# A change to a kernel

A Trainium2 kernel in raw Bass. Each change is traced through the code before it is run; then its result is given, and at the end why.

## The inputs

From the reference program:

~~~python
D_MODEL = 2048
BATCH = 1
SEQ = 256
DEPTH = 1
MIX_WIDTH = D_MODEL
POOL_WIDTH = MIX_WIDTH // 2
POOL_WINDOWS = (2, 4, 8, 16)
POOL_GROUP = POOL_WIDTH // len(POOL_WINDOWS)
ATTN_WIDTH = MIX_WIDTH - POOL_WIDTH
HEAD_DIM = 128
N_HEADS = ATTN_WIDTH // HEAD_DIM
DILATED_PATTERNS = ((128, 1), (512, 4), (2048, 16))
MAX_WINDOW = max(w for w, _ in DILATED_PATTERNS)
Q_BLOCK = 128
IN_WIDTH = POOL_WIDTH + 3 * ATTN_WIDTH
D_FF = 4 * D_MODEL
NORM_EPS = 1e-6
N_MEM = 256
D_MIX = D_MODEL
D_DELTA = D_MIX // 2
D_CONV = D_MIX - D_DELTA
DN_HEADS = 8
DN_HEAD_DIM = D_DELTA // DN_HEADS
DN_CONV_W = 4
DN_CHUNK = 64
CF_CONV_W = 31
XA_HEADS = 4
XA_HEAD_DIM = D_MODEL // XA_HEADS
D_FF_2 = 4 * D_MODEL
EPS = 1e-6
D_IN = 4 * D_DELTA + 2 * DN_HEADS + 2 * D_CONV
_drawn_inputs = setup_inputs
def setup_inputs(seed=0):
    out = dict(first_inputs(seed))
    for name, value in second_inputs(seed + 1).items():
        if name != "x":
            out[name + "_2"] = value
    return out
def setup_inputs(seed=0):
    import zlib
    import numpy as np
    out = dict(_drawn_inputs(seed))
    spreads = {}
    factors = {'norm_mix_g_2': 3.596,
     'dn_norm_g_2': 8.0,
     'cf_dw_b_2': 3.221,
     'cf_ln_g_2': 20.3,
     'cf_ln_b_2': 23.556,
     'norm_xa_g_2': 8.0,
     'norm_mem_g_2': 8.0,
     'norm_mlp_g_2': 12.62,
     'norm_final_g_2': 22.649}
    for name, (base, spread) in spreads.items():
        noise = np.random.default_rng([zlib.crc32(name.encode()), seed]).standard_normal(out[name].shape)
        drawn = base * np.exp(spread * noise) if base else spread * noise
        out[name] = __import__('jax').numpy.asarray(drawn.astype(out[name].dtype))
    for name, factor in factors.items():
        out[name] = (out[name] * factor).astype(out[name].dtype)
    return out
~~~

## The kernel

This version passes the check below. Parts that the changes do not touch are left out, as marked.

~~~python
from contextlib import ExitStack
import numpy as np
import concourse.bass as bass
from concourse import mybir
F32 = mybir.dt.float32
F32R = mybir.dt.float32r
ACT = mybir.ActivationFunctionType
ALU = mybir.AluOpType
AX_X = mybir.AxisListType.X
P = 128
T = 256
TT = T // P
D = 2048
KT = D // P
FF = 4 * D
HALF = FF // 2
HK = HALF // P
EPS = 1e-6
COLS = 1024
BANK = 512
STEP = 2
# ... lines 22 to 24 left out
SIDE = 32
HEADS = 8
HD = 128
CHUNK = 64
# ... lines 29 to 33 left out
XHEADS = 4
XHD = D // XHEADS
XDT = XHD // P
# ... lines 37 to 42 left out
    same = (i[:, None] // CHUNK) == (i[None, :] // CHUNK)
# ... lines 44 to 72 left out
        self.eng, self.sem, self.n = eng, sem, 0
# ... lines 74 to 78 left out
def build(nc, x, mem, vectors, squares, alibi, pool_avg, w_in, pool_w, pool_scale, w_out, w_up, w_down,
          final_g, w_in2, a_log, dt_bias, w_out2, wq, wk, wv, wo, w1, w2, final_g2, out):
    ctx = ExitStack()
    with ctx:
        def sem(name):
            return ctx.enter_context(nc.semaphore(name))
# ... lines 85 to 87 left out
        def at(name, shape, where, dtype=F32):
            return nc.alloc_sbuf_tensor_at(name, shape, dtype, offset=base + int(where * KB))
        X = at("residual", [P, TT, D], 0)
        HHI = at("stationary_hi", [P, KT, T], 16, F32R)
        HLO = at("stationary_lo", [P, KT, T], 32, F32R)
# ... lines 93 to 151 left out
        rden = small("rden", [P, 2, 2])
# ... lines 153 to 175 left out
        XT = units_at("inverse_t", 3)
# ... lines 177 to 180 left out
        KBG = at("k_beta_decayed", [P, TT, HEADS, HD], slot(0))
        U = at("u", [P, TT, HEADS, HD], slot(5))
        WT = at("w_t", [P, HEADS, T], slot(7))
# ... lines 184 to 220 left out
        KV = at("kv", [P, 4, TT, COLS], slot(1))
        V_0, K_0, K_1, V_1 = (KV[:, n] for n in range(4))
        KXT = at("kx_t", [P, KT, T], slot(8))
        QX = at("qx", [P, TT, D], slot(5))
        QXT = at("qx_t", [P, KT, T], slot(2))
        PX = at("probs", [P, 2, TT, T], slot(7))
        PXT = at("xprobs_t", [P, 2, TT, T], slot(7) + 4)
        ps = ctx.enter_context(nc.psum_tensor("ps", [P, 8, BANK], F32))
# ... lines 229 to 264 left out
        ht_hi = sem("ht_hi")
        ht_lo = sem("ht_lo")
# ... lines 267 to 346 left out
        c_sq_summed = sem("c_sq_summed")
        c_var = sem("c_var")
        c_rstd = sem("c_rstd")
        c_diag = sem("c_diag")
        c_spread = sem("c_spread")
        uw_done = sem("uw_done")
        uw_ready = sem("uw_ready")
        state_ready = sem("state_ready")
        sd_ready = sem("sd_ready")
        ws_done = sem("ws_done")
        vn_ready = sem("vn_ready")
        qs_ready = sem("qs_ready")
# ... lines 359 to 369 left out
        kx_ready = sem("kx_ready")
        xscored = sem("xscored")
        xmax = sem("xmax")
# ... lines 373 to 380 stand in the diff
        S_MLP, P_MLP = S_OUT + 2 * PS, P_OUT + 2
        HALF_STEPS = 4 * PS + 2 * (HK // STEP)
        HALF_PASSES = 6
# ... lines 384 to 396 left out
        (H_IN, H_OUT, H_MLP, H_IN2, H_MEM, H_OUT2, H_XQ, H_XO, H_MLP2) = range(9)
# ... lines 398 to 429 left out
        def wait_used(eng, name):
# ... lines 431 to 444 left out
            else:
                h, half = name
                eng.wait_ge(ht_hi, KT * h + KT // 2 * (half + 1))
                eng.wait_ge(ht_lo, KT * h + KT // 2 * (half + 1))
# ... lines 449 to 472 left out
            tokens = [i for i in ALL if i not in BY_POOL.get(name, ())]
            move(eng, name, tokens, hidden_landed, moved(name)[0] - 64 * len(tokens))
        def move_by_pool(eng, name):
# ... lines 476 to 482 stand in the diff
        def gain(k):
            return VEC[:, k // P, k % P:k % P + 1]
        def rstd_of(n, t):
# ... lines 486 to 500 left out
        def _(sp):
# ... lines 502 to 507 left out
            def load_pass(s0, w, c0, first=0, behind=None, move=None):
                for k in range(PS):
                    load(s0 + k, blocks(w)[(first + k) % PS, :, :, c0:c0 + COLS])
                    if k == behind:
                        move()
            def load_x(n, first, end):
                cols = slice(first * P, end * P)
                sp.dma_start(X[:, :, cols], x.rearrange("(t p) d -> p t d", p=P)[:, :, cols]).then_inc(x_landed[n], 16)
            def load_mlp(m, s0, p_m, h, up, down):
                rows = down.rearrange("(h s j p) n -> h s p j n", h=2, j=STEP, p=P)
                for half in range(2):
                    h0, p0, q0 = s0 + half * HALF_STEPS, p_m + half * HALF_PASSES, 8 * m + 4 * half
                    for p in range(4):
                        c0 = half * HALF + p * COLS
                        for k in range(PS):
                            load(h0 + p * PS + k, blocks(up)[k, :, :, c0:c0 + COLS])
# ... lines 524 to 527 left out
                    for d in range(2):
                        for k in range(HK // STEP):
                            load(h0 + 4 * PS + d * (HK // STEP) + k, rows[half, k, :, :, d * COLS:(d + 1) * COLS])
# ... lines 531 to 586 left out
        def _(pool):
# ... lines 588 to 596 left out
            def root(n, width, power=None, times=None):
                cols = slice(TT * n, TT * n + TT)
# ... lines 599 to 648 left out
            move_by_pool(pool, "mm0")
            move_by_pool(pool, "mm1")
            move_by_pool(pool, "gl")
            pool.wait_ge(ht_hi, KT * (H_MEM + 1))
            pool.wait_ge(ht_lo, KT * (H_MEM + 1))
            pool.memset(CIN31[:, :, 0:DW - 1], 0.0).then_inc(pad31_ready, 1)
            pool.wait_ge(uw_done, 2)
            pool.wait_ge(exps_ready, 1)
            for n in range(1, T // CHUNK - 1):
                pool.wait_ge(state_ready, n)
                pool.tensor_tensor(SD[:], ST[:], egl[:, n, :].unsqueeze(2).broadcast_to([P, HEADS, HD]), ALU.mult).then_inc(sd_ready, 1)
            pool.wait_ge(osq_ready, 1)
            own.mark(pool.tensor_scalar(osum[:], osum[:], 1.0 / HD, EPS, ALU.mult, ALU.add))
# ... lines 662 to 681 left out
            for t in range(TT):
                col = slice(TT * N_F2 + t, TT * N_F2 + t + 1)
# ... lines 684 to 693 left out
        def _(pe):
# ... lines 695 to 702 left out
            def turn8(src, half, group):
                turn_tiles(src, KT // 2 * half, KT // 2 * (half + 1), group)
# ... lines 705 to 711 left out
            def stationary(h, k=KT):
                pe.wait_ge(ht_hi, KT * h + k)
                pe.wait_ge(ht_lo, KT * h + k)
# ... lines 715 to 741 left out
            def as_it_comes(s, t):
                for j in range(STEP):
                    k = STEP * s + j
                    xh = HHI[:, k, t * P:(t + 1) * P]
                    xl = HLO[:, k, t * P:(t + 1) * P]
                    if t == 0:
                        pe.wait_ge(ht_hi, k + 1)
# ... lines 749 to 754 left out
                    if t == 0:
                        pe.wait_ge(ht_lo, k + 1)
# ... lines 757 to 795 left out
            def mlp(m, s_m, p_m, h):
                pe.wait_ge(ht_lo, KT * h + KT // 2)
# ... lines 798 to 822 left out
            def during_wq_in(k, j):
# ... lines 824 to 826 left out
                elif (k, j) == (6, 0):
                    pe.wait_ge(ht_lo, KT * H_IN + KT)
# ... lines 829 to 831 left out
                elif (k, j) == (2, 0):
                    pe.wait_ge(x_landed[0], 32)
                    pe.wait_ge(ht_lo, KT * H_IN + KT // 2)
# ... lines 835 to 912 left out
            pe.wait_ge(ht_lo, KT * H_OUT + KT // 2)
# ... lines 914 to 928 left out
            def during_q(k, j):
                if (k, j) == (PS - 2, 0):
                    stationary(H_IN2)
                    pe.wait_ge(ba_split, 2)
                    for f in range(KT):
                        if f:
                            pe.matmul(ps[0:NBA, 4, 0:T], BAW[:, f, 0:NBA], HLO[:, f, :], start=False, stop=False)
                        last = pe.matmul(ps[0:2 * NBA, 4, 0:T], BAW[:, f, :], HHI[:, f, :], start=f == 0, stop=f == KT - 1)
                        if f == 0:
                            pe.matmul(ps[0:NBA, 4, 0:T], BAW[:, f, 0:NBA], HLO[:, f, :], start=False, stop=False)
# ... lines 939 to 944 left out
            def during_k(k, j):
                if (k, j) == (5, 0):
# ... lines 947 to 952 left out
                    for n in range(T // CHUNK):
                        r = CHUNK * (n % 2)
                        last = pe.matmul(ps[:, n % 2, 32 + n // 2 * HEADS:32 + (n // 2 + 1) * HEADS], ONES[r:r + CHUNK, :],
                                         gate[r:r + CHUNK, n // 2, :], start=True, stop=True)
# ... lines 957 to 966 left out
            def during_ga(k, j):
# ... lines 968 to 986 left out
                elif k == 6:
                    pe.wait_ge(qk2_ready, 3)
                    for n in range(U16):
                        for r in (0, CHUNK):
                            u = (n + r // CHUNK * HEADS) % U16
                            t, h = u // HEADS, u % HEADS
                            tokens = slice(t * P + r, t * P + r + CHUNK)
                            last = pe.matmul(ps[r:r + CHUNK, 4 + u // 4, (u % 4) * P:(u % 4 + 1) * P],
# ... lines 995 to 1010 left out
            def during_wk0(k, j):
                if j:
                    return
                if k == 4:
                    pe.wait_ge(v_ready, 1)
                    for u in range(U16):
                        t, h = u // HEADS, u % HEADS
                        last = pe.matmul(ps[:, 4 + u // 4, (u % 4) * P:(u % 4 + 1) * P], XT[:, u, :], VTOK[:, t, h * HD:(h + 1) * HD], start=True, stop=True)
                    last.then_inc(uw_done, 1)
# ... lines 1020 to 1029 stand in the diff
                    return
                n = k // 2
                t, r = n // 2, CHUNK * (n % 2)
                rows = slice(r, r + CHUNK)
                if k == 0:
                    return
                if k % 2 == 0:
# ... lines 1037 to 1040 left out
                    other = slice(CHUNK - r, P - r)
                    for h in range(HEADS):
                        tokens = slice(t * P + r, t * P + r + CHUNK)
                        pe.matmul(ps[rows, 4 + h // 4, (h % 4) * P:(h % 4 + 1) * P], WT[:, h, tokens], ST[:, h, :], start=True, stop=True)
                        last = pe.matmul(ps[other, 6 + h // 4, (h % 4) * P:(h % 4 + 1) * P], QT2[:, h, tokens], ST[:, h, :], start=True, stop=True)
                    last.then_inc(ws_done, 1)
                else:
                    pe.wait_ge(kdec_ready, 1)
                    if n == 0:
                        pe.wait_ge(uw_ready, 2)
# ... lines 1051 to 1053 left out
                    if n + 1 < T // CHUNK:
                        for h in range(HEADS):
                            last = pe.matmul(ps[:, 4 + h // 4, (h % 4) * P:(h % 4 + 1) * P], KTOK[rows, t, h * HD:(h + 1) * HD], U[rows, t, h, :], start=True, stop=True)
# ... lines 1057 to 1061 left out
            def during_wv1(k, j):
                if (k, j) == (6, 0):
                    left(P_KV + 2)
                    pe.wait_ge(o_final, TT)
                    turn8(lambda k, t: O[:, t, k, :], 0, 1)
# ... lines 1067 to 1083 left out
            pe.wait_ge(ht_lo, KT * H_IN2 + KT // 2)
# ... lines 1085 to 1103 left out
            pe.wait_ge(ht_lo, KT * H_OUT2 + KT // 2)
            gemm_pass(S_OUT2, P_OUT2, during_out0, H_OUT2)
            gemm_pass(S_OUT2 + PS, P_OUT2 + 1)
            pe.wait_ge(ht_lo, KT * H_XQ + KT // 2)
            gemm_pass(S_Q, P_Q, None, H_XQ)
            def xscores(h, b0):
                for q in range(TT):
                    for d in range(XDT):
                        last = pe.matmul(ps[:, b0 + h % 2, q * T:(q + 1) * T], QXT[:, XDT * h + d, q * P:(q + 1) * P],
# ... lines 1113 to 1133 stand in the diff
                    left(P_Q)
                    turn_rows(lambda c, t: QX[:, t, c * P:(c + 1) * P], 1, kx_turned)
                elif k == 3:
# ... lines 1137 to 1145 left out
            def during_wo0(k, j):
                if (k, j) == (0, 1):
                    left(P_Q + 1)
                    turn_rows(lambda c, t: QX[:, t, COLS + c * P:COLS + (c + 1) * P], 0, kx_turned)
# ... lines 1150 to 1153 left out
                elif (k, j) == (2, 0):
                    xturn(2, 0)
                    xturn(3, 0)
# ... lines 1157 to 1162 stand in the diff
            gemm_pass(S_O + PS, P_O + 1)
            mlp(1, S_MLP2, P_MLP2, H_MLP2)
            last_two_steps(S_END - 2)
        @block.scalar
        def _(act):
            own = Own(act, act_own)
            def split_next(s):
# ... lines 1170 to 1175 left out
                act.activation(WHI[:, s % NSPLIT], RAW[:, s % NRAW], ACT.Copy).then_inc(hi_ready, 1)
# ... lines 1177 to 1179 left out
            def split_turned(h, g, half, group):
                split_tiles(h, g, KT // 2 * half, KT // 2 * (half + 1), group)
            def split_tiles(h, g, first, end, group):
                for k in range(first, end):
                    act.wait_ge(turned, TURNED[h] + k // 2 + 1)
                    v = ps[:, 4 * group + (k % 8) // 2, (k % 2) * T:(k % 2 + 1) * T]
                    if g is None:
                        act.activation(HHI[:, k, :], v, ACT.Copy).then_inc(ht_hi, 1)
                    else:
                        act.activation(HHI[:, k, :], v, ACT.Copy, scale=gain(g(k))).then_inc(ht_hi, 1)
            def split_blocks(h, g0, half):
                wait_landed(act, (h, half))
                for m in range(KT // 2):
                    k = KT // 2 * half + m
                    act.activation(HHI[:, k, :].rearrange("p (j r) -> p j r", r=SIDE),
                                   blocks_of((h, half))[1][:, :, :, m, :].rearrange("p t i r -> p (t i) r"), ACT.Copy, scale=gain(g0 + k)).then_inc(ht_hi, 1)
            def left(s_end, p, t, dst, func=ACT.Copy, norm=None):
# ... lines 1197 to 1209 left out
            def mlp(m, s_m, p_m, norm, h, g_of):
                for half in range(2):
                    s0, p0, q0 = s_m + half * HALF_STEPS, p_m + half * HALF_PASSES, 8 * m + 4 * half
                    def hidden_hi(p):
                        act.wait_ge(hidden_squared, q0 + p + 1)
                        for t in range(TT):
                            act.activation(AHI[:, 8 * p:8 * p + 8, t * P:(t + 1) * P].rearrange("p m (i r) -> p m i r", r=SIDE),
                                           RS[:, t].rearrange("p i m r -> p m i r"), ACT.Copy).then_inc(at_hi, 1)
# ... lines 1218 to 1239 left out
            def turned_probs(h):
# ... lines 1241 to 1244 left out
                act.activation(PT1[:, s, :], ps[:, 2 + s, 0:NS], ACT.Copy).then_inc(pt_ready, 1)
            act.dma_start(X[:, :, 0:T], x.rearrange("(t p) d -> p t d", p=P)[:, :, 0:T]).then_inc(x_landed[0], 16)
            act.wait_ge(halves_ready, 1)
            act.activation(table_warm[:], halves[:, 0:1], ACT.Copy)
            act.wait_ge(vec_ready, 1)
            split_tiles(H_IN, lambda k: G_IN + k, 0, STEP, 1)
            act.wait_ge(first_landed, 16)
            act.activation(WHI[:, 0, 0], RAW[:, 0, 0], ACT.Copy).then_inc(first_hi, 1)
            act.wait_ge(raw_landed[0], 16)
            act.activation(WHI[:, 0, 1], RAW[:, 0, 1], ACT.Copy).then_inc(hi_ready, 1)
            split_tiles(H_IN, lambda k: G_IN + k, STEP, 2 * STEP, 1)
            for n in range(4):
                for k in range(PS):
# ... lines 1258 to 1268 left out
                    elif n in (1, 2) and k == 5:
                        wait_landed(act, ("aq", "ak")[n - 1])
                        act.activation((QT, KTT)[n - 1][:].rearrange("p h (j r) -> p h j r", r=SIDE),
                                       RS_U[:].rearrange("p t i m r -> p m (t i) r"), ACT.Copy).then_inc((qt_ready, kt_ready)[n - 1], 1)
# ... lines 1273 to 1287 left out
            for n in range(2):
                for k in range(PS):
                    if n > 0 or k >= AHEAD:
                        split_next(S_OUT + n * PS + k)
                    if (n, k) == (0, 2):
                        act.wait_ge(pooled, 1)
                        act.activation(DT[:].rearrange("p h t -> p (h t)"), ps[:, 4:8, :].rearrange("p b n -> p (b n)"), ACT.Copy).then_inc(pooled_ready, 1)
# ... lines 1295 to 1306 left out
            act.activation(BAW[:, :, 0:NBA], BARAW[:], ACT.Copy).then_inc(ba_split, 1)
            flat_low = ps[:, 0:4, :].rearrange("p b n -> p (b n)")
            flat_high = ps[:, 4:8, :].rearrange("p b n -> p (b n)")
            def conv_load(n):
# ... lines 1311 to 1314 left out
                act.activation(CIN[:, :, CONV - 1:].rearrange("p c (j r) -> p c j r", r=SIDE), RS[:].rearrange("p t i m r -> p m (t i) r"), ACT.Copy).then_inc(cin_ready, 1)
# ... lines 1316 to 1318 left out
            def back_store(n, dst):
                wait_landed(act, ("bq", None, "bv")[n])
                act.activation(dst[:, 0, :].rearrange("p (h i c) -> p h i c", h=HEADS, c=SIDE),
                               (RS_BQ, None, RS_BV)[n][:, :, 0].rearrange("p i h c -> p h i c"), ACT.Copy).then_inc(sec0, 1)
            def conv_store(dst, group):
                act.wait_ge(conv_back, 1)
                act.activation(dst[:, 0, :], ps[:, 4 * group:4 * group + 2, :].rearrange("p b n -> p (b n)"), ACT.Copy).then_inc(sec0, 1)
# ... lines 1326 to 1341 left out
            for k in range(PS):
# ... lines 1343 to 1354 left out
                elif k == 5:
                    act.wait_ge(gate_summed, 1)
                    act.activation(egl[:].rearrange("p (t b) h -> p b t h", b=2), ps[:, 0:2, 32:48].rearrange("p b (t h) -> p b t h", h=HEADS), ACT.Exp)
                    act.activation(gcs[:].rearrange("p t h -> p (t h)"), ps[:, 0, 0:U16], ACT.Copy).then_inc(gcs_ready, 1)
# ... lines 1359 to 1365 left out
            for k in range(PS):
# ... lines 1367 to 1371 left out
                elif k in (4, 5):
                    if k == 4:
                        act.wait_ge(rows_ready, 1)
                        act.activation(GROWS[0:U16, :], ps[0:U16, 4, 0:P], ACT.Copy).then_inc(diag_ready, 1)
# ... lines 1376 to 1394 left out
            for k in range(PS):
# ... lines 1396 to 1399 left out
                if k in (2, 3, 4):
                    act.wait_ge(qk2_turned, k - 1)
                    dst = (QT2, KT2[:], KBT)[k - 2]
                    act.activation(dst.rearrange("p h t -> p (h t)"), flat_high, ACT.Copy).then_inc(qk2_ready, 1)
# ... lines 1404 to 1408 left out
            def split_memory(n):
                for k in MEMORY_TILES[n]:
# ... lines 1411 to 1413 left out
                    act.activation(HHI[:, k, :].rearrange("p (j r) -> p j r", r=SIDE), RS_M[2 * k // KT][:, :, :, k % (KT // 2), :].rearrange("p t i r -> p (t i) r"),
                                   ACT.Copy, scale=gain(G_MEM + k)).then_inc(ht_hi, 1)
            for k in range(PS):
# ... lines 1417 to 1419 left out
                elif k == LEVELS:
                    act.wait_ge(w_done, k - 1)
                    act.wait_ge(xw_done, k - 2)
                    act.activation(WL[:], of_level(4), ACT.Copy).then_inc(inv_a, 1)
                    act.wait_ge(inv_done, 1)
                    act.wait_ge(inv_b, 1)
                    for r in (0, CHUNK):
                        rows, cols = slice(r, r + SIDE), slice(r + SIDE, r + CHUNK)
                        last = act.activation(XT[rows, 0:PAIRS, cols], of_level(6)[rows],
                                              ACT.Copy, scale=-1.0)
                    last.then_inc(inv_a, 1)
                split_memory(k)
            for k in range(PS):
# ... lines 1433 to 1438 left out
                elif k == 2:
                    wait_landed(act, "gl")
                    act.wait_ge(pad31_ready, 1)
                    act.activation(CIN31[:, :, DW - 1:].rearrange("p c (j r) -> p c j r", r=SIDE), RS_U[:].rearrange("p t i m r -> p m (t i) r"), ACT.Copy).then_inc(c31_in, 1)
                elif k == 3:
                    act.wait_ge(c31_in, 1)
                    act.wait_ge(bke_ready, 1)
                    for t in range(TT):
                        for h in range(HEADS):
                            last = act.activation(KBG[:, t, h, :], KTOK[:, t, h * HD:(h + 1) * HD], ACT.Copy, scale=bke[:, t, h:h + 1])
                    last.then_inc(kbg_ready, 1)
                elif k == 4:
                    act.wait_ge(uw_done, 1)
                    act.activation(U[:].rearrange("p t h d -> p (t h d)"), flat_high, ACT.Copy).then_inc(uw_ready, 1)
                elif k == 5:
                    act.wait_ge(uw_done, 2)
                    act.activation(WT[:].rearrange("p h t -> p (h t)"), flat_high, ACT.Copy).then_inc(uw_ready, 1)
                elif k == 6:
                    act.wait_ge(kbg_ready, 1)
                    act.wait_ge(exps_ready, 1)
                    for t in range(TT):
                        for h in range(HEADS):
                            v = KTOK[:, t, h * HD:(h + 1) * HD]
                            last = act.activation(v, v, ACT.Copy, scale=kd[:, t, h:h + 1])
                    last.then_inc(kdec_ready, 1)
            for k in range(PS):
# ... lines 1465 to 1468 left out
                if k == 1:
                    act.wait_ge(state_done, 1)
                    act.activation(ST[:], ps[:, 4:6, :].rearrange("p b (h d) -> p (b h) d", d=HD), ACT.Copy).then_inc(state_ready, 1)
                elif k == 3:
                    act.wait_ge(attn_done, 1)
                    act.activation(O[0:CHUNK, 0], ps[0:CHUNK, 6:8, :].rearrange("p b (h d) -> p (b h) d", d=HD), ACT.Copy).then_inc(qs_ready, 1)
                elif k % 2 == 0 and k:
                    n = k // 2
                    t, rows = n // 2, slice(CHUNK * (n % 2), CHUNK * (n % 2) + CHUNK)
                    other = slice(CHUNK - rows.start, P - rows.start)
                    act.wait_ge(ws_done, n)
                    act.activation(O[rows, t], ps[other, 6:8, :].rearrange("p b (h d) -> p (b h) d", d=HD), ACT.Copy).then_inc(qs_ready, 1)
            for k in range(PS):
# ... lines 1482 to 1494 left out
                if k in (5, 6):
                    t = k - 5
                    for h in range(HEADS):
                        u = t * HEADS + h
                        last = act.activation(O[:, t, h, :], O[:, t, h, :], ACT.Copy, scale=orst[:, u:u + 1])
                    last.then_inc(o_final, 1)
            for k in range(PS):
                split_next(S_KV + 3 * PS + k)
                if k == 0:
                    for t in range(TT):
                        left(S_KV + 3 * PS, P_KV + 2, t, V_0[:, t, :])
                elif k == 6:
                    split_turned(H_OUT2, lambda k: G_DN, 0, 1)
            for k in range(PS):
                split_next(S_OUT2 + k)
                if k == 0:
                    left(S_OUT2, P_KV + 3, 0, V_1[:, 0, :])
# ... lines 1512 to 1515 left out
                elif k in (3, 4):
                    act.wait_ge(c_final, k - 2)
                    for c in range(4 * k - 12, 4 * k - 8):
                        act.activation(CS[:, c, :], COUT31[:, c, :], ACT.Silu, scale=dw_vec(1, c), bias=dw_vec(2, c)).then_inc(cs_ready, 1)
                        act.wait_ge(cs_ready, c + 1)
                        act.activation(HHI[:, HEADS + c, :], CS[:, c, :], ACT.Copy).then_inc(ht_hi, 1)
            for k in range(PS):
                split_next(S_OUT2 + PS + k)
                if k in (1, 3):
                    n = (k - 1) // 2
                    wait_landed(act, ("xk0", "xk1")[n])
                    act.activation(KXT[:, 8 * n:8 * n + 8, :].rearrange("p h (j r) -> p h j r", r=SIDE),
                                   (RS_XQ, RS_U)[n][:].rearrange("p t i m r -> p m (t i) r"), ACT.Copy).then_inc(kx_ready, 1)
                elif k == 6:
                    split_blocks(H_XQ, G_XQ, 0)
            def xprobs_of(h, b0):
                s = h % 2
                act.wait_ge(xmax, h + 1)
                if h >= 2:
                    act.wait_ge(xturned, h - 1)
                for q in range(TT):
# ... lines 1537 to 1552 stand in the diff
                    split_next(S_Q + n * PS + k)
                    if (n, k) == (0, 1):
                        act.wait_ge(out1, P_OUT2 + 2)
# ... lines 1556 to 1558 left out
                    elif (n, k) == (1, 0):
                        left(S_Q + PS, P_Q, 0, QX[:, 0, 0:COLS], norm=N_XQ)
                    elif (n, k) == (1, 2):
                        act.wait_ge(kx_turned, 1)
                        act.activation(QXT[:, 0:8, :].rearrange("p k t -> p (k t)"), flat_high, ACT.Copy).then_inc(kx_ready, 1)
                    elif (n, k) == (1, 4):
                        xprobs_of(0, 4)
                        xprobs_of(1, 4)
# ... lines 1567 to 1577 stand in the diff
                for k in range(PS):
                    if n > 0 or k >= AHEAD:
                        split_next(S_O + n * PS + k)
                    if (n, k) == (0, 1):
                        xprobs_of(2, 0)
                        xprobs_of(3, 0)
                    elif (n, k) == (0, 2):
# ... lines 1585 to 1592 stand in the diff
            mlp(1, S_MLP2, P_MLP2, N_MLP2, H_MLP2, G_MLP2)
            def square_last(t, c):
                act.wait_ge(last_added, 2 * t + c + 1)
                act.activation(ps[:, 2 * t + c, :], X[:, t, COLS + c * BANK:COLS + (c + 1) * BANK], ACT.Square,
                               accum_out=ss_last[:, t, c:c + 1]).then_inc(last_sq, 1)
            def scale_early(t, c):
# ... lines 1599 to 1601 left out
                act.activation(v, v, ACT.Copy, scale=rstd_of(N_F2, t)).then_inc(early_final, 1)
# ... lines 1603 to 1613 left out
        def _(dve):
            own = Own(dve, dve_own)
            def split_next(s):
# ... lines 1617 to 1620 left out
                dve.tensor_tensor(WLO[:, s % NRAW], RAW[:, s % NRAW], WHI[:, s % NSPLIT].bitcast(F32), ALU.subtract).then_inc(lo_ready, 1)
            def split_turned(h, g, half, group):
                split_tiles(h, g, KT // 2 * half, KT // 2 * (half + 1), group)
            def split_tiles(h, g, first, end, group):
                for k in range(first, end):
                    dve.wait_ge(ht_hi, KT * h + k // 2 * 2 + 2)
                    v = ps[:, 4 * group + (k % 8) // 2, (k % 2) * T:(k % 2 + 1) * T]
                    if g is None:
                        dve.tensor_tensor(HLO[:, k, :], v, HHI[:, k, :].bitcast(F32), ALU.subtract).then_inc(ht_lo, 1)
                    else:
                        dve.scalar_tensor_tensor(HLO[:, k, :], v, gain(g(k)), HHI[:, k, :].bitcast(F32), ALU.mult, ALU.subtract).then_inc(ht_lo, 1)
            def turn(name, rows, p):
                if name in RT_AFTER:
                    wait_landed(dve, RT_AFTER[name])
                for t, o in enumerate((out0, out1)):
                    dve.wait_ge(o, p + 1)
                    dve.transpose(blocks_of(name)[0][:, t, :].rearrange("p (g m r) -> p g m r", g=P // SIDE, r=SIDE),
                                  rows[:, t, :].rearrange("p (m g r) -> p g m r", g=P // SIDE, r=SIDE)).then_inc(blocks_turned, 1)
# ... lines 1639 to 1647 left out
            def split_blocks(h, g0, half):
                for m in range(KT // 2):
                    k = KT // 2 * half + m
                    dve.wait_ge(ht_hi, KT * h + k // 2 * 2 + 2)
                    dve.scalar_tensor_tensor(HLO[:, k, :].rearrange("p (j r) -> p j r", r=SIDE),
                                             blocks_of((h, half))[1][:, :, :, m, :].rearrange("p t i r -> p (t i) r"), gain(g0 + k),
                                             HHI[:, k, :].bitcast(F32).rearrange("p (j r) -> p j r", r=SIDE),
                                             ALU.mult, ALU.subtract).then_inc(ht_lo, 1)
# ... lines 1656 to 1663 left out
            def add_residual(s_end, p, c0):
                for t, o in enumerate((out0, out1)):
# ... lines 1666 to 1670 left out
                    v = X[:, t, c0:c0 + COLS]
# ... lines 1672 to 1675 left out
            def add_scaled(s_end, p, c0, norm):
                dve.wait_ge(rstd_ready, norm + 1)
                for t, o in enumerate((out0, out1)):
# ... lines 1679 to 1683 left out
                    v = X[:, t, c0:c0 + COLS]
# ... lines 1685 to 1688 left out
            def mlp(m, s_m, p_m, norm, h, g_of):
                for half in range(2):
# ... lines 1691 to 1706 left out
                    def hidden_lo(p):
                        for t in range(TT):
                            dve.wait_ge(at_hi, TT * (q0 + p) + t + 1)
                            tiles = slice(8 * p, 8 * p + 8), slice(t * P, (t + 1) * P)
                            dve.tensor_tensor(ALO[:, tiles[0], tiles[1]].rearrange("p m (i r) -> p m i r", r=SIDE),
                                              RS[:, t].rearrange("p i m r -> p m i r"),
                                              AHI[:, tiles[0], tiles[1]].bitcast(F32).rearrange("p m (i r) -> p m i r", r=SIDE), ALU.subtract).then_inc(at_lo, 1)
# ... lines 1714 to 1776 left out
            dve.tensor_tensor(WLO[:, 0, 0], RAW[:, 0, 0], WHI[:, 0, 0].bitcast(F32), ALU.subtract).then_inc(first_lo, 1)
            dve.wait_ge(hi_ready, 1)
            dve.tensor_tensor(WLO[:, 0, 1], RAW[:, 0, 1], WHI[:, 0, 1].bitcast(F32), ALU.subtract).then_inc(lo_ready, 1)
# ... lines 1780 to 1834 left out
            dve.tensor_tensor(BAW[:, :, NBA:], BARAW[:], BAW[:, :, 0:NBA].bitcast(F32), ALU.subtract).then_inc(ba_split, 1)
# ... lines 1836 to 1938 left out
            for k in range(PS):
# ... lines 1940 to 1950 left out
                elif 3 <= k < 3 + CONV:
                    if k == 6:
                        dve.wait_ge(gcs_ready, 1)
                        dve.tensor_tensor(kd[:].rearrange("p t h -> p (t h)"), ps[:, 0, 16:16 + U16], gcs[:].rearrange("p t h -> p (t h)"), ALU.subtract).then_inc(kd_sub, 1)
# ... lines 1955 to 1986 left out
            for k in range(PS):
# ... lines 1988 to 2008 left out
                elif k in (6, 7):
# ... lines 2010 to 2013 left out
                    dve.tensor_tensor(dst[:].rearrange("p u (b c) -> p u b c", c=CHUNK), grams.unsqueeze(2).broadcast_to([P, U16, 2, CHUNK]),
                                      DEC[:].rearrange("p u (b c) -> p u b c", c=CHUNK), ALU.mult).then_inc(gram_ready, 1)
                    if k == 7:
# ... lines 2017 to 2021 left out
                        for g in range(P // SIDE):
                            rows = slice(g * SIDE, (g + 1) * SIDE)
# ... lines 2024 to 2028 left out
            def split_memory(n):
                for k in MEMORY_TILES[n]:
                    dve.wait_ge(ht_hi, KT * H_MEM + k // 2 * 2 + 2)
                    dve.wait_ge(w_used, S_IN2 + 5 * PS + k // STEP + 1)
                    dve.scalar_tensor_tensor(HLO[:, k, :].rearrange("p (j r) -> p j r", r=SIDE),
                                             RS_M[2 * k // KT][:, :, :, k % (KT // 2), :].rearrange("p t i r -> p (t i) r"), gain(G_MEM + k),
                                             HHI[:, k, :].bitcast(F32).rearrange("p (j r) -> p j r", r=SIDE), ALU.mult, ALU.subtract).then_inc(ht_lo, 1)
            for k in range(PS):
# ... lines 2037 to 2043 left out
                elif k <= LEVELS:
# ... lines 2045 to 2051 left out
                    else:
                        dve.wait_ge(xn_ready, k - 1)
                        at_diagonal(XT[:, 0:PAIRS, :], XPT).then_inc(inv_b, 1)
# ... lines 2055 to 2066 left out
                elif k == LEVELS:
                    dve.wait_ge(inv_done, 1)
                    own.wait()
                    for r in (0, CHUNK):
                        rows, cols = slice(r, r + SIDE), slice(r + SIDE, r + CHUNK)
# ... lines 2072 to 2095 left out
            for k in range(PS):
                split_next(S_KV + PS + k)
                n = k // 2
                t, r = n // 2, CHUNK * (n % 2)
                rows = slice(r, r + CHUNK)
                if k == 0:
                    dve.wait_ge(uw_ready, 1)
                elif k % 2 == 0:
                    dve.wait_ge(ws_done, n)
                    dve.tensor_tensor(U[rows, t], U[rows, t], two(4)[rows], ALU.subtract).then_inc(vn_ready, 1)
                else:
                    if 1 <= n < T // CHUNK - 1:
# ... lines 2108 to 2110 left out
                    if r:
                        seen = slice(CHUNK if t == 0 else 0, P)
# ... lines 2113 to 2125 left out
            for k in range(PS):
                split_next(S_KV + 3 * PS + k)
                if k == 6:
                    split_turned(H_OUT2, lambda k: G_DN, 0, 1)
                conv31_step(3 * PS + k)
            for k in range(PS):
                split_next(S_OUT2 + k)
                if k in (5, 6):
                    if k == 6:
                        dve.wait_ge(ht_hi, KT * (H_OUT2 + 1))
                        dve.wait_ge(ht_lo, KT * (H_OUT2 + 1))
                    turn(("xk0", "xk1")[k - 5], (K_0, K_1)[k - 5], P_KV + k - 5)
                elif k == 0:
                    left(S_OUT2, P_KV + 3, V_1[:, 1, :])
# ... lines 2140 to 2157 left out
                elif k in (3, 4):
                    for c in range(4 * k - 12, 4 * k - 8):
                        dve.wait_ge(ht_hi, KT * H_OUT2 + HEADS + c + 1)
                        dve.tensor_tensor(HLO[:, HEADS + c, :], CS[:, c, :], HHI[:, HEADS + c, :].bitcast(F32), ALU.subtract).then_inc(ht_lo, 1)
# ... lines 2162 to 2171 left out
            def xmaxima(h, b0):
                s = h % 2
                dve.wait_ge(xscored, h + 1)
                if h >= 2:
                    dve.wait_ge(xprobs, h - 1)
# ... lines 2177 to 2196 stand in the diff
                        split_next(S_Q + n * PS + k)
                    if (n, k) == (0, 1):
                        turn_residual(H_XQ, 1)
                    elif (n, k) == (0, 3):
                        split_blocks(H_XQ, G_XQ, 1)
                    elif (n, k) == (1, 0):
                        left(S_Q + PS, P_Q, QX[:, 1, 0:COLS], N_XQ)
# ... lines 2204 to 2215 stand in the diff
                    if n > 0 or k >= AHEAD:
                        split_next(S_O + n * PS + k)
# ... lines 2218 to 2228 stand in the diff
                        turn_residual(H_MLP2, 0)
                    elif (n, k) == (1, 6):
                        split_blocks(H_MLP2, G_MLP2, 0)
# ... lines 2232 to 2237 left out
            def gain_last(t, c):
                dve.wait_ge(last_added, 2 * t + c + 1)
                cols = slice(COLS + c * BANK, COLS + (c + 1) * BANK)
# ... lines 2241 to 2256 left out
def kernel(**inputs):
# ... lines 2258 to 2262 left out
    def rows(*names):
# ... lines 2264 to 2267 left out
    vectors = _np.stack([
        rows("norm_mix_g", "attn_out_norm_g", "pool_out_norm_g", "norm_mlp_g", "norm_mix_g_2", "norm_xa_g_2", "norm_mem_g_2",
             "norm_mlp_g_2", "norm_final_g"),
        rows("dn_conv_w_2", "cf_dw_b_2", "cf_ln_g_2", "cf_ln_b_2", "dn_norm_g_2"),
# ... lines 2272 to 2291 left out
~~~

## The check

Each version is built for the chip and then run in the instruction-level simulator with its race detector on. The run must end, and the outputs must be finite and agree with the reference within bounds. A version can fail by a data race, a semaphore race, a deadlock, NaN or inf, wrong values, a read of memory that it has not written, or a refusal by the build. The simulator fills memory that was never written with NaN and refuses most reads of bytes that still belong to an earlier tile.

## Change 1, to the kernel above

~~~diff
--- before.py
+++ after.py
@@ -373,8 +373,8 @@
         xprobs = sem("xprobs")
         xturned = sem("xturned")
         xpt = sem("xpt")
-        xnormed = sem("xnormed")
         xatt = sem("xatt")
+        xout = sem("xout")
         PS = D // (STEP * P)
         S_IN, P_IN = 0, 0
         S_OUT, P_OUT = S_IN + 4 * PS, P_IN + 4
@@ -476,7 +476,7 @@
             tokens = BY_POOL[name]
             move(eng, name, tokens, second_landed, moved(name)[1] - 64 * len(tokens))
         MEMORY_TILES = [range(0)] * 3 + [range(4), range(4, 6), range(6, 8), range(8, 10), range(10, 12), range(12, 14), range(14, 16)]
-        TURNED = {H_IN: 0, H_OUT: 8, H_OUT2: 16}
+        TURNED = {H_IN: 0, H_OUT: 8, H_OUT2: 16, H_XO: 20}
         (N_IN, N_ATT, N_POOL, N_MLP, N_F1, N_IN2, N_MEM, N_XQ, N_MLP2, N_F2) = range(NORMS)
         G_IN, G_OUT, G_MLP, G_IN2, G_XQ, G_MEM, G_MLP2, G_F1 = 0, 16, 32, 48, 64, 80, 96, 112
         G_DN = P + CONV * QK_TILES + 3 * HEADS
@@ -1020,10 +1020,13 @@
                 elif k == 5:
                     pe.wait_ge(uw_ready, 1)
                     pe.wait_ge(kbg_ready, 1)
-                    for h in range(HEADS):
+                    for n in range(HEADS):
                         for t in range(TT):
-                            last = pe.matmul(ps[:, 4 + h // 2, (h % 2) * T + t * P:(h % 2) * T + (t + 1) * P],
-                                             KBG[:, t, h, :], XT[:, t * HEADS + h, :], start=True, stop=True)
+                            for r in (0, CHUNK):
+                                h = (n + r // CHUNK * (HEADS // 2)) % HEADS
+                                c0 = (h % 2) * T + t * P + r
+                                last = pe.matmul(ps[:, 4 + h // 2, c0:c0 + CHUNK], KBG[r:r + CHUNK, t, h, :],
+                                                 XT[r:r + CHUNK, t * HEADS + h, r:r + CHUNK], start=True, stop=True)
                     last.then_inc(uw_done, 1)
             def during_wk1(k, j):
                 if j:
@@ -1113,21 +1116,22 @@
                                          KXT[:, XDT * h + d, :], start=d == 0, stop=d == XDT - 1)
                 last.then_inc(xscored, 1)
             def xturn(h, b0):
-                pe.wait_ge(xnormed, h + 1)
+                pe.wait_ge(xprobs, h + 1)
                 for k in range(TT):
                     for q in range(TT):
                         last = pe.transpose(ps[:, b0 + 2 + h % 2, k * T + q * P:k * T + (q + 1) * P], PX[:, h % 2, q, k * P:(k + 1) * P], IDENT)
                 last.then_inc(xturned, 1)
             def xattend(h, b0):
                 pe.wait_ge(xpt, h + 1)
-                for d in range(XDT):
-                    c0 = (h % 2) * XHD + d * P
+                for q in range(TT):
                     for k in range(TT):
-                        last = pe.matmul(ps[:, b0 + 2 * (h % 2) + d // 2, (d % 2) * T:(d % 2 + 1) * T],
-                                         (V_0, V_1)[h // 2][:, k, c0:c0 + P], PXT[:, h % 2, k, :], start=k == 0, stop=k == TT - 1)
-                    if d % 2:
-                        last.then_inc(xatt, 1)
+                        last = pe.matmul(ps[:, b0 + 2 * (h % 2) + q, :], PXT[:, h % 2, k, q * P:(q + 1) * P],
+                                         (V_0, V_1)[h // 2][:, k, (h % 2) * XHD:(h % 2 + 1) * XHD], start=k == 0, stop=k == TT - 1)
+                last.then_inc(xatt, 1)
             def during_wq1(k, j):
+                if (k, j) == (7, 1):
+                    pe.wait_ge(xout, 2)
+                    turn8(lambda k, t: QX[:, t, k * P:(k + 1) * P], 0, 1)
                 if j:
                     return
                 if k == 2:
@@ -1157,6 +1161,9 @@
                 elif (k, j) == (3, 0):
                     xattend(2, 0)
                     xattend(3, 0)
+                elif (k, j) == (3, 1):
+                    pe.wait_ge(xout, XHEADS)
+                    turn8(lambda k, t: QX[:, t, k * P:(k + 1) * P], 1, 0)
             gemm_pass(S_Q + PS, P_Q + 1, during_wq1)
             pe.wait_ge(ht_lo, KT * H_XO + KT // 2)
             gemm_pass(S_O, P_O, during_wo0, H_XO)
@@ -1537,16 +1544,11 @@
                     last = act.activation(PX[:, s, q, :], ps[:, b0 + s, q * T:(q + 1) * T], ACT.Exp, bias=nmax[:, s, q:q + 1],
                                           scale=float(XHD) ** -0.5, accum_out=den[:, h, q:q + 1])
                 last.then_inc(xprobs, 1)
-            def split_attended(h, b0):
-                for n in range(2):
-                    act.wait_ge(xatt, 2 * h + n + 1)
-                    k = XDT * h + 2 * n
-                    act.activation(HHI[:, k:k + 2, :].rearrange("p k t -> p (k t)"), ps[:, b0 + 2 * (h % 2) + n, :], ACT.Copy).then_inc(ht_hi, 2)
             def xturned_probs(h, b0):
                 s = h % 2
                 act.wait_ge(xturned, h + 1)
                 if h >= 2:
-                    act.wait_ge(xatt, 2 * (h - 1))
+                    act.wait_ge(xatt, h - 1)
                 act.activation(PXT[:, s].rearrange("p k t -> p (k t)"), ps[:, b0 + 2 + s, :], ACT.Copy).then_inc(xpt, 1)
             for n in range(2):
                 for k in range(PS):
@@ -1567,11 +1569,9 @@
                     elif (n, k) == (1, 5):
                         xturned_probs(0, 4)
                         xturned_probs(1, 4)
-                    elif (n, k) == (1, 6):
-                        split_attended(0, 4)
-                        split_attended(1, 4)
             split_next(S_O)
             left(S_Q + 2 * PS, P_Q + 1, 0, QX[:, 0, COLS:2 * COLS], norm=N_XQ)
+            split_turned(H_XO, None, 0, 1)
             act.wait_ge(kx_turned, 2)
             act.activation(QXT[:, 8:16, :].rearrange("p k t -> p (k t)"), flat_low, ACT.Copy).then_inc(kx_ready, 1)
             for n in range(2):
@@ -1585,8 +1585,7 @@
                         xturned_probs(2, 0)
                         xturned_probs(3, 0)
                     elif (n, k) == (0, 3):
-                        split_attended(2, 0)
-                        split_attended(3, 0)
+                        split_turned(H_XO, None, 1, 0)
                     elif (n, k) == (1, 6):
                         split_blocks(H_MLP2, G_MLP2, 0)
             ahead(S_MLP2)
@@ -2177,20 +2176,14 @@
                 own.mark(dve.tensor_reduce(nmax[:, s, :], ps[:, b0 + s, :].rearrange("p (q k) -> p q k", q=TT), AX_X, ALU.max))
                 own.wait()
                 dve.tensor_scalar(nmax[:, s, :], nmax[:, s, :], -float(XHD) ** -0.5, None, ALU.mult).then_inc(xmax, 1)
-            def xnormalised(h):
+            def xweighted(h, b0):
                 s = h % 2
-                dve.wait_ge(xprobs, h + 1)
+                dve.wait_ge(xatt, h + 1)
                 own.mark(dve.reciprocal(rden[:, s, :], den[:, h, :]))
                 own.wait()
                 for q in range(TT):
-                    last = dve.tensor_scalar(PX[:, s, q, :], PX[:, s, q, :], rden[:, s, q:q + 1], None, ALU.mult)
-                last.then_inc(xnormed, 1)
-            def split_attended(h, b0):
-                for n in range(2):
-                    k = XDT * h + 2 * n
-                    dve.wait_ge(ht_hi, KT * H_XO + k + 2)
-                    dve.tensor_tensor(HLO[:, k:k + 2, :].rearrange("p k t -> p (k t)"), ps[:, b0 + 2 * (h % 2) + n, :],
-                                      HHI[:, k:k + 2, :].bitcast(F32).rearrange("p k t -> p (k t)"), ALU.subtract).then_inc(ht_lo, 2)
+                    last = dve.tensor_scalar(QX[:, q, h * XHD:(h + 1) * XHD], ps[:, b0 + 2 * s + q, :], rden[:, s, q:q + 1], None, ALU.mult)
+                last.then_inc(xout, 1)
             for n in range(2):
                 for k in range(PS):
                     if n > 0 or k >= AHEAD:
@@ -2204,12 +2197,11 @@
                     elif (n, k) == (1, 4):
                         xmaxima(0, 4)
                         xmaxima(1, 4)
-                        xnormalised(0)
-                        xnormalised(1)
                     elif (n, k) == (1, 6):
-                        split_attended(0, 4)
-                        split_attended(1, 4)
+                        xweighted(0, 4)
+                        xweighted(1, 4)
             split_next(S_O)
+            split_turned(H_XO, None, 0, 1)
             left(S_Q + 2 * PS, P_Q + 1, QX[:, 1, COLS:2 * COLS], N_XQ)
             for n in range(2):
                 for k in range(PS):
@@ -2218,11 +2210,10 @@
                     if (n, k) == (0, 1):
                         xmaxima(2, 0)
                         xmaxima(3, 0)
-                        xnormalised(2)
-                        xnormalised(3)
                     elif (n, k) == (0, 3):
-                        split_attended(2, 0)
-                        split_attended(3, 0)
+                        xweighted(2, 0)
+                        xweighted(3, 0)
+                        split_turned(H_XO, None, 1, 0)
                     elif (n, k) == (1, 0):
                         add_residual(S_O + PS, P_O, 0)
                     elif (n, k) == (1, 1):
~~~

### Trace

1. Hunks in order.
- Semaphore `xnormed` goes and `xout` comes.
- `TURNED` gains `H_XO: 20`.
- The W matmuls at `during_wk0` k == 5 split into K=64 row halves: KBG, XT, banks 4 to 7.
- `xturn` waits on `xprobs`. `xattend` puts queries on partitions, banks b0+2(h%2)+q, one `xatt` per head.
- `during_wq1` (7,1) waits `xout` 2 and turns QX tiles 0..7 into group 1.
- `during_wo0` (3,1) waits `xout` 4 and turns tiles 8..15 into group 0.
- ACT: `split_attended` goes, the `xatt` threshold becomes h-1, and `split_turned(H_XO, None, ...)` is added twice.
- DVE: `xnormalised` and `split_attended` go; `xweighted` and two `split_turned` calls come.

2. W matmuls, values. The output is `ps[:, 4 + h // 2, c0:c0 + CHUNK]` with c0 = (h%2)·256 + t·128 + r. For n=0, t=0: r=0 gives h=0, bank 4, columns 0..63; r=64 gives h=4, bank 6, columns 64..127. For n=7, t=1: r=0 gives h=7, bank 7, columns 384..447; r=64 gives h=11%8=3, bank 5, columns 448..511. Each r runs over all eight heads and both t, so all 4x512 columns are written once. The layout is the old one, as WT's reader expects. Dropping the cross-chunk terms needs XT to be zero there. The printed writes to XT off the 32-row diagonal go to `slice(r, r + SIDE)` by `slice(r + SIDE, r + CHUNK)`, inside a chunk, and gating and states are per CHUNK; the old product needed zeros there too. The values agree.

3. Do the two row tiles share a bank? The Trainium skill's PSUM page says TensorE writes from different row tiles into one bank at once collide. Bank order is 4,6,4,6 (n=0), 4,6,4,6 (n=1), 5,7,... (n=2,3), then 6,4 (n=4,5) and 7,5 (n=6,7). At the switch from n=3 to n=4 the sequence is r=0 bank 5, r=64 bank 7, r=0 bank 6, r=64 bank 4. The last r=64 write to bank 6 is the 8th matmul and the first r=0 write to it is the 17th, eight apart with others between. The last r=0 write to bank 4 is the 7th and the first r=64 one is the 18th. Neighbours always differ in bank, and matmuls complete in program order. Every one is a single `start=True, stop=True`, so cleared bits harm no open sum. Both operands start at partition r, a legal row tile.

4. Earlier users of banks 4 to 7: `pe.wait_ge(uw_ready, 1)` follows ACT's copy of U out of flat_high, and `kbg_ready` covers KBG. `uw_done` still rises once, on the last matmul. Closed.

5. PX. `xprobs_of` writes PX and den and ends in `xprobs`; `xturn(h)` waits `xprobs` h+1. For h=2 in slot 0, ACT waits `xturned` 1, and DVE no longer touches PX. nmax slot 0 is rewritten by `xmaxima(2)` after `xprobs` 1. Closed.

6. `xattend` geometry. Bank b0+2+h%2, columns k·T+q·P, holds keys k on partitions by queries q, copied to `PXT[:, s]` as [k, q]. The lhsT `PXT[:, h % 2, k, q*P:(q+1)*P]` is keys by queries, and the rhs is V keys k by 512 columns at (h%2)·512 of V_0 or V_1. The output is [128 queries, 512], one full bank, with N=512 at the limit. k=0 starts and k=1 accumulates, one group per bank at a time.

7. Banks. h=0 writes 4,5, the scores of heads 0 and 1. `xpt` 1 follows `xprobs_of(1, 4)` on ACT, which itself waited for `xmaxima(1)`. h=1 writes 6,7, where the turned probabilities lay; `xpt` 2 comes after both copies. Meanwhile DVE's `xweighted(0)` reads 4,5 only. With b0=0 the same holds for 0..3. PXT slot reuse: h=2 waits `xatt` 1 and h=3 waits `xatt` 2, matching one increment per head.

8. `xweighted`: `dve.wait_ge(xatt, h + 1)` no longer names `xprobs`. den reaches DVE through ACT's `xprobs`, PE's wait in `xturn(h)`, then the later `xatt`. rden is followed by `own.wait()`. The scale commutes with the sum over keys, and exp is at most 1, so the numbers remain sound. The DVE op has one PSUM input and a [P,1] SBUF scalar, and writes SBUF: legal.

9. Is QX still needed when it is overwritten? Heads 0 and 1 write columns 0..1023, last read by `turn_rows` before `kx_turned` 1. ACT copied QXT, raised `kx_ready`, and PE's scores came after the turn in its queue, so `xatt` is later. Heads 2 and 3 write columns 1024..2047, read by `turn_rows(..., 0, kx_turned)` at wo0 (0,1); `xatt` 3 is later. DVE's and ACT's `left` into columns 1024.. touch a different half from the turn at (7,1). Closed.

10. Turn counts. `split_tiles` waits `TURNED[h] + k // 2 + 1`, one per pair of tiles. H_IN uses 8, H_OUT 8, and H_OUT2 turns only half 0, which is 4, so H_XO starts at 20. Tile 0 waits 21, tile 7 waits 24, tile 8 waits 25, tile 15 waits 28. `turn_rows` signals `kx_turned` instead. `turn_tiles`' body is left out, but its other readers fix one increment per pair. Tile numbers for half 1 are 8..15, and QX has D columns, so `k * P` stays in range.

11. Stationary overwrite. H_XQ is used through all of the pass at S_Q+PS. ACT's `split_turned(H_XO, None, 0, 1)` stands after `left(S_Q + 2 * PS, P_Q + 1, 0, ...)`, which takes that pass's finished output for t=0 only; tiles 0..7 of the stationary were last read in the pass's steps 0 to 3. DVE's is before its own `left`; is HLO overwritten early? Each tile waits `ht_hi` of H_XO, which ACT raises only after its `left`. Closed. Half 1 is later still.

12. PSUM for the turns. At (7,1) group 1 is banks 4..7: DVE has finished reading by `xout` 2, and the running pass accumulates elsewhere, since these same banks held attention. ACT and DVE stay apart in a bank because DVE waits `ht_hi` for both tiles of a pair. The wo0 pass takes banks 4..7 after `pe.wait_ge(ht_lo, KT * H_XO + KT // 2)`, by which every group 1 read is over. Group 0 at (3,1) is banks 0..3, after `xout` 4. The next pass into them follows the need for tiles 8..15, whose split reads those banks; the second-half wait lies in the omitted `gemm_pass`, which the old code used with the same H_XO counts.

13. Deadlock. PE at (7,1) waits `xout` 2; DVE at (1,6) has split its step, then waits `xatt` 2, issued by PE earlier in the pass (the exact trip is omitted). By then DVE has split step 7 of the pass, which PE needs at (7,0); it depends on no later PE work. ACT's `left` needs only the pass's t=0 matmuls, which PE issues before the turns, without waiting on ACT's splits of H_XO. DVE's split waits for ACT, then does `left`; PE's (0,1) wait for it comes after `ht_lo` half 0. At wo0, PE (3,1) waits `xout` 4; DVE (0,3) needs `xatt` 4 from (3,0); ACT (0,3) waits `turned` 25..28 from (3,1). All needed splits of step 3 precede. No cycle.

14. Forecast. No fault was found. The riskiest new access is the early placement of DVE's H_XO split over HLO, closed by `dve.wait_ge(ht_hi, KT * h + k // 2 * 2 + 2)` with ACT's `left` before it. What remains open is the unseen `gemm_pass` and `turn_tiles`. The version is expected to pass.

Verdict before the run: it passes the check (chance of passing: 88 in 100).

### Result

The version failed with a data race.

~~~text
PsumBankConflict: PSUM bank conflict (core 0): PE WRITE(ps) and the earlier PE WRITE(ps) both use PSUM bank 6, partitions 0-31, and nothing orders them: the earlier instruction is PE instruction #6155 and engine PE is only synchronized with PE instructions through #6123. PSUM collision: two Tensor Engine matmuls from different row tiles (stationary operands at SBUF partitions 64 and 0, tiling mode 64x128) write the same PSUM bank quadrant (partitions 0-127 and 0-127) without ordering. The PE array runs different row tiles of one tiling mode concurrently; on trn2 this is NRT error 1004 (PSUM_COLLISION) at 4 or more fp32 columns per matmul and silently wrong sums at 1-2 columns.
Prior Instruction I-8784 :  PE Matmult out=[dt.float32@ps_set+3520:[[4096, 128], [1, 64]]] in=[dt.float32@inverse_t_119_set+132800:[[2048, 64], [1, 64]], dt.float32@k_beta_decayed_126_set+132736:[[2048, 64], [1, 128]]] start_tensor_calc=True stop_tensor_calc=True tile_size=(64, 128) tile_position=(64, 0) 
Current Instruction I-8793 :  PE Matmult out=[dt.float32@ps_set+3072:[[4096, 128], [1, 64]]] in=[dt.float32@inverse_t_119_set+512:[[2048, 64], [1, 64]], dt.float32@k_beta_decayed_126_set+512:[[2048, 64], [1, 128]]] start_tensor_calc=True stop_tensor_calc=True tile_size=(64, 128) tile_position=(0, 0) 
~~~

## Trying a fix

The message sets two W matmuls of `during_wk0` k == 5 against each other. The prior write, offset 3520, is bank 6 column 448: n=1, t=1, r=64, h=5. The current write, offset 3072, is bank 6 column 0: n=4, t=0, r=0, h=4. They are 9 matmuls apart, in row tiles 64 and 0, with no wait between. The new `for r in (0, CHUNK)` loop brings this about: for n below 4, r=0 fills banks 4, 5 and r=64 fills 6, 7; from n=4 they swap. Distance in the queue and completion order do not order row tiles. A repair can make PE wait for the first half's completion before the swap. One wait there covers all four banks and keeps the row halves. A separate semaphore leaves the `uw_done` thresholds alone.

~~~diff
--- before.py
+++ after.py
@@ -351,4 +351,5 @@
         c_spread = sem("c_spread")
         uw_done = sem("uw_done")
+        wt_half = sem("wt_half")
         uw_ready = sem("uw_ready")
         state_ready = sem("state_ready")
@@ -1028,4 +1029,7 @@
                                 last = pe.matmul(ps[:, 4 + h // 2, c0:c0 + CHUNK], KBG[r:r + CHUNK, t, h, :],
                                                  XT[r:r + CHUNK, t * HEADS + h, r:r + CHUNK], start=True, stop=True)
+                        if n == HEADS // 2 - 1:
+                            last.then_inc(wt_half, 1)
+                            pe.wait_ge(wt_half, 1)
                     last.then_inc(uw_done, 1)
             def during_wk1(k, j):
~~~

The 16th W matmul raises `wt_half`, and PE waits for it before the 17th. Each half then keeps r=0 and r=64 on disjoint banks, and the swap is ordered. The wait depends only on matmuls already issued, so it cannot deadlock, and `uw_done` keeps its counts. The risks are one more semaphore beside the unseen ones and a second fault in the reworked cross attention, whose turn counts and left-out helpers the first fault may have hidden. Chance of passing: 85 in 100.

The patched version passed the check.

The run confirms that one wait between the 16th and 17th W matmuls orders the bank swap, and the check found no second fault behind it; the patched version was not run on a chip. The patch cures the fault and keeps the row halves. It gives up the overlap of the two groups of sixteen matmuls at the swap. The turn counts and the cross-attention hunks passed with it, but no run tested them alone.

## Why change 1 failed

The deciding rule is in the message and on the Trainium skill's PSUM page: different row tiles may not access one bank at once, and software must order them. Disjoint columns do not help.

The earlier kernel used all 128 rows in each of these W matmuls, so they formed no separate row tiles. A chip faces the same rule, but whether matmuls nine apart in issue overlap there was not run.

The trace in hindsight. Step 3 went wrong. It found the shared bank and the exact pair, the 8th and 17th matmuls, then closed the question with "Neighbours always differ in bank, and matmuls complete in program order." It took spacing plus completion order to keep a later matmul from starting before an earlier one ends. The Trainium skill's TensorE page has different row tiles starting about 4 ns apart and running together, so ordered completion is not separation. The printed loop has no wait from its first matmul to `last.then_inc(uw_done, 1)`, which showed the pair unordered. The count was also loose: the pair is nine apart, with eight between.

Step 4 holds in closing on `uw_done` rising once on the last matmul: the patched version keeps that single increment, and it passes. Step 14 ranked the HLO split as riskiest and so passed over this access.

To carry over. When matmuls use different row tiles, as when a contraction is split into row halves at different start partitions, check that no PSUM bank and quadrant is written from two row tiles of one tiling mode without a wait for the earlier write's completion or an explicit drain between; issue distance and in-order completion are not such an ordering.
